# A change to a kernel

A Trainium2 kernel in Tile. Each change is traced through the code before it is run; then its result is given, and at the end why.

## The inputs

From the reference program:

~~~python
D_MODEL = 1024
BATCH = 1
SEQ = 1024
DEPTH = 2
N_A = max(1, DEPTH // 2)
N_B = DEPTH - N_A
D_CONV = D_MODEL
CONV_K = 3
N_HEADS = 16
HEAD_DIM = D_MODEL // N_HEADS
D_ATTN = N_HEADS * HEAD_DIM
Q_BLOCK = 128
EPS = 1e-6
DEPTH_2 = 1
HEAD_DIM_2 = 64
SWA_HEADS = 8
SWA_KV_HEADS = 2
SWA_GROUP = SWA_HEADS // SWA_KV_HEADS
WINDOW = 128
DIFF_HEADS = 4
DIFF_VDIM = 2 * HEAD_DIM_2
BLOCK = 128
D_FF = 2816
CONV_WIDTH = 3
RMS_EPS = 1e-6
NEG_INF = -1e30
SWA_Q = SWA_HEADS * HEAD_DIM_2
SWA_KV = SWA_KV_HEADS * HEAD_DIM_2
DIFF_QK = DIFF_HEADS * 2 * HEAD_DIM_2
DIFF_V = DIFF_HEADS * DIFF_VDIM
IN_COLS = SWA_Q + 2 * SWA_KV + 2 * DIFF_QK + DIFF_V + 2 * D_MODEL
_drawn_inputs = setup_inputs
def setup_inputs(seed=0):
    out = dict(first_inputs(seed))
    for name, value in second_inputs(seed + 1).items():
        if name != "x":
            out[name + "_2"] = value
    return out
def setup_inputs(seed=0):
    import zlib
    import numpy as np
    out = dict(_drawn_inputs(seed))
    spreads = {}
    factors = {'a_mod_b': 3.803,
     'a_norm_g': 3.612,
     'kv_mod_b': 8.0,
     'kv_norm_g': 8.0,
     'b_mod_b': 8.0,
     'b_norm_g': 8.0,
     'final_norm_g': 2.803,
     'norm1_g_2': 8.0,
     'swa_sinks_2': 200.0,
     'diff_subln_g_2': 45.981,
     'norm2_g_2': 8.0,
     'conv_b_2': 25.121,
     'final_g_2': 22.742}
    for name, (base, spread) in spreads.items():
        noise = np.random.default_rng([zlib.crc32(name.encode()), seed]).standard_normal(out[name].shape)
        drawn = base * np.exp(spread * noise) if base else spread * noise
        out[name] = __import__('jax').numpy.asarray(drawn.astype(out[name].dtype))
    for name, factor in factors.items():
        out[name] = (out[name] * factor).astype(out[name].dtype)
    return out
~~~

## The kernel

This version passes the check below. Parts that the changes do not touch are left out, as marked.

~~~python
from contextlib import ExitStack
import concourse.bass as bass
import concourse.tile as tile
from concourse import mybir
from concourse._compat import with_exitstack
from concourse.masks import make_identity
F32 = mybir.dt.float32
F32R = mybir.dt.float32r
BF16 = mybir.dt.bfloat16
ACTF = mybir.ActivationFunctionType
ALU = mybir.AluOpType
AX = mybir.AxisListType
D = 1024
S = 1024
HT = 512
NB = 8
NJ = 8
DFF = 2816
NF = DFF // 128
EPS = 1e-6
NEG = -1e30
LAM_INIT = 0.2
# ... lines 23 to 28 stand in the diff
        self.side = []
        self.busy = False
    def spawn(self, gen, delay=0.0):
        self.side.append([self.t + delay, gen])
    def _step(self, s):
        self.busy = True
# ... lines 35 to 40 left out
    def pe(self, us):
        self.t += us
        if self.busy:
            return
        while True:
            due = [s for s in self.side if s[0] <= self.t]
            if not due:
                return
            self._step(min(due, key=lambda s: s[0]))
    def until(self, cond):
        guard = 0
        while not cond():
# ... lines 53 to 55 left out
            s = min(self.side, key=lambda s: s[0])
# ... lines 57 to 71 left out
):
    nc = tc.nc
    mm = nc.tensor.matmul
    act = nc.scalar.activation
    vec = nc.vector
    sch = Sched()
    const = ctx.enter_context(tc.tile_pool(name="const", bufs=1))
    p4 = ctx.enter_context(tc.tile_pool(name="p4", bufs=N4))
    p2 = ctx.enter_context(tc.tile_pool(name="p2", bufs=N2))
    tp = ctx.enter_context(tc.tile_pool(name="tp", bufs=12))
# ... lines 82 to 85 left out
    def nm(s):
        uid[0] += 1
        return f"{s}_{uid[0]}"
    def big(shape, dt=F32, name="b"):
        return p4.tile([128] + shape, dt, tag="b4", name=nm(name))
    def sml(w=HT, dt=F32, name="s"):
        return p2.tile([128, w], dt, tag="s2", name=nm(name))
    def tiny(w, name="t"):
        return tp.tile([128, w], F32, tag="tn", name=nm(name))
    def bank(name="ps"):
        return pp.tile([128, HT], F32, tag="bk", name=nm(name))
    def f32(ap):
        return ap.bitcast(F32)
    class Piece:
        def __init__(self, w, k0, nk, c0, nc_):
            self.w, self.k0, self.nk, self.c0, self.nc = w, k0, nk, c0, nc_
            self.raw = self.h = self.l = None
        def view(self, t):
            return t[:, 0:self.nk * self.nc].rearrange("p (k c) -> p k c", k=self.nk)
        def load(self):
            self.raw = sml(self.nk * self.nc, name="wr")
            src = self.w[self.k0 * 128:(self.k0 + self.nk) * 128, self.c0:self.c0 + self.nc]
            nc.sync.dma_start(out=self.view(self.raw), in_=src.rearrange("(k p) c -> p k c", p=128))
        def split(self):
            n = self.nk * self.nc
            h = sml(n, F32R, "wh")
            nc.scalar.copy(out=h, in_=self.raw)
            lo = sml(n, F32R, "wl")
            vec.tensor_tensor(out=lo, in0=self.raw, in1=f32(h), op=ALU.subtract)
            self.h, self.l, self.raw = self.view(h), self.view(lo), None
    stream = []
    nload = [0]
    nsplit = [0]
    nused = [0]
    AHEAD_SPLIT = 3
    AHEAD_LOAD = 6
    def advance(n):
        while nload[0] < min(len(stream), n + AHEAD_LOAD):
            stream[nload[0]].load()
            nload[0] += 1
        while nsplit[0] < min(len(stream), n + AHEAD_SPLIT):
            stream[nsplit[0]].split()
            nsplit[0] += 1
    def use(pc):
# ... lines 130 to 133 left out
    def chunk(w, c0, nk=8, k0=0, width=128):
        per = HT // width
        return [Piece(w, k0 + i, min(per, nk - i), c0, width) for i in range(0, nk, per)]
    A = {}
    def act_tile(key, name="act"):
        t = big([2, HT], F32R, name)
        A[key] = t
        return t
    def split_to(key, src, h_from=None):
        t = big([2, HT], F32R, "act")
        nc.scalar.copy(out=t[:, 0, :], in_=src)
        vec.tensor_tensor(out=t[:, 1, :], in0=src, in1=f32(t[:, 0, :]), op=ALU.subtract)
        A[key] = t
    def drop(name, half=None):
        for k in [k for k in A if k[0] == name and (half is None or k[2] == half)]:
            del A[k]
    def proj(pieces, name, half, ps=None, k_off=0, first=True, last=True):
        if ps is None:
            ps = bank("pj")
        nk = sum(p.nk for p in pieces)
        k = 0
        for pc in pieces:
            use(pc)
            for i in range(pc.nk):
                key = (name, k_off + k, half)
# ... lines 159 to 167 left out
    def proj_tok(pieces, name, half, b, ps, c0):
        nk = sum(p.nk for p in pieces)
        k = 0
        for pc in pieces:
            use(pc)
            for i in range(pc.nk):
                key = (name, k, half)
                if key not in A:
                    sch.until(lambda: key in A)
                a = A[key]
                o = ps[:, c0:c0 + pc.nc]
                ah, al = a[:, 0, b * 128:(b + 1) * 128], a[:, 1, b * 128:(b + 1) * 128]
                mm(o, lhsT=ah, rhs=pc.h[:, i, :], start=k == 0, stop=False)
                mm(o, lhsT=ah, rhs=pc.l[:, i, :], start=False, stop=False)
                mm(o, lhsT=al, rhs=pc.h[:, i, :], start=False, stop=k == nk - 1)
                k += 1
                sch.pe(0.36)
    def lagged(jobs, lag):
        for p, _ in jobs:
# ... lines 187 to 195 left out
    def alone(jobs, half):
        for p, _ in jobs:
# ... lines 198 to 200 left out
                fn(half, p)
        return run
    ident = const.tile([128, 128], F32, name="ident")
    ones = const.tile([128, 128], F32, name="ones")
    identb = const.tile([128, 128], BF16, name="identb")
# ... lines 206 to 218 stand in the diff
            n = ap.shape[0] // 128
# ... lines 220 to 231 stand in the diff
            V[n] = t[:, 8 * i:8 * i + 8]
        return t
    mod_a = mod_names("a", ["a_sh", "a_sc", "a_gt"])
    mod_kv = mod_names("kv", ["kv_sh", "kv_sc"])
    mod_b = mod_names("b", ["b_sh", "b_sc", "b_gt"])
    mod_2 = mod_names("2", ["sh1", "sc1", "gt1", "sh2", "sc2", "gt2"])
    sc1 = const.tile([128, 8], F32, name="silu_c")
    sc2 = const.tile([128, 8], F32, name="silu_c2")
    GS = {}
    def make_gs(name, scale, g):
        t = const.tile([128, 8], F32, name=f"gs_{name}")
        vec.scalar_tensor_tensor(out=t, in0=V[scale], scalar=1.0, in1=V[g], op0=ALU.add, op1=ALU.mult)
        GS[name] = t
    def gemv_acc(w, c0, sc, q):
        acc = sml(name="acc")
        for k in range(8):
            wt = sml(name="mw")
            q.dma_start(out=wt, in_=w[k * 128:(k + 1) * 128, c0:c0 + HT])
            if k == 0:
                vec.tensor_scalar(out=acc, in0=wt, scalar1=sc[:, 0:1], scalar2=None, op0=ALU.mult)
            else:
# ... lines 253 to 277 stand in the diff
        vec.reciprocal(out=y, in_=y)
        t = tiny(width)
        vec.tensor_tensor(out=t, in0=y, in1=y, op=ALU.mult)
        vec.tensor_tensor(out=t, in0=t, in1=v, op=ALU.mult)
        vec.tensor_scalar(out=t, in0=t, scalar1=-0.5, scalar2=1.5, op0=ALU.mult, op1=ALU.add)
# ... lines 283 to 306 stand in the diff
    def norm_apply(xt, rb, gs, sh, key):
        t = sml(name="nt")
        vec.tensor_tensor(out=t, in0=xt, in1=rb, op=ALU.mult)
        act(out=t, in_=t, func=ACTF.Identity, scale=gs, bias=sh)
        split_to(key, t)
# ... lines 312 to 315 left out
    k_d = scratch("k_d", [8, 128, 2, S], F32R)
    v_d = scratch("v_d", [128, 8, D])
    q_d = scratch("q_d", [16, 128, S], F32R)
# ... lines 319 to 329 left out
    def store(dst, src):
        nc.gpsimd.dma_start(out=dst, in_=src)
    def hs(half):
        return slice(half * HT, (half + 1) * HT)
    flags = set()
    halo = const.tile([128, 8, 2], F32, name="halo")
    st_a = {}
    def job_a(j, which):
        c0 = {"b": 0, "c": D, "u": 2 * D, "z": 3 * D}[which] + j * 128
        def fn(half, pieces):
            ps = proj(pieces, "hA", half)
            st = st_a.setdefault((j, half), {})
# ... lines 342 to 371 left out
    def res_jobs(w, name, gate, x_dram, out_dram, done=None, extra_g=None, k0=0, nk=8):
        st = {}
        def job(j):
            def fn(half, pieces):
                xo = sml(name="xo")
                nc.sync.dma_start(out=xo, in_=x_dram[j, :, hs(half)])
                ps = proj(pieces, name, half)
                xn = sml(name="xn")
                vec.scalar_tensor_tensor(out=xn, in0=ps, scalar=V[gate][:, j:j + 1], in1=xo,
                                         op0=ALU.mult, op1=ALU.add)
                if out_dram is not None:
                    store(out_dram[j, :, hs(half)], xn)
                if done is not None:
                    s = st.setdefault(half, {"x": [], "acc": [None, None]})
                    s["x"].append(xn)
                    for a, g in enumerate([None, extra_g]):
                        if a and g is None:
                            continue
                        sq = sml(name="sq")
                        act(out=sq, in_=xn, func=ACTF.Square, scale=V[g][:, j:j + 1] if g else 1.0)
                        if j == 0:
                            s["acc"][a] = sq
                        else:
                            vec.tensor_tensor(out=s["acc"][a], in0=s["acc"][a], in1=sq, op=ALU.add)
                if j == 7:
                    drop(name, half)
                    if done is not None:
                        sch.spawn(done(half, st.pop(half)))
# ... lines 400 to 416 stand in the diff
    def consume_kv(half, rb, xs):
        RB[half] = rb
        for j in range(NJ):
            norm_apply(xs[j], rb, GS["kv"][:, j:j + 1], V["kv_sh"][:, j:j + 1], ("hkv", j, half))
            xs[j] = None
            if j % 2:
                yield 1.0
        flags.add(("rb", half))
    def hb_side(half):
        while ("rb", half) not in flags:
            yield 2.0
        for j in range(NJ):
            t = sml(name="xb")
            nc.sync.dma_start(out=t, in_=x1_d[j, :, hs(half)])
            yield 3.0
            norm_apply(t, RB[half], GS["b"][:, j:j + 1], V["b_sh"][:, j:j + 1], ("hb", j, half))
            yield 3.0
        del RB[half]
    def keep_k(k_dst):
        def post(ps, half):
            kh, kl = sml(dt=F32R, name="kh"), sml(dt=F32R, name="kl")
            nc.scalar.copy(out=kh, in_=ps)
            vec.tensor_tensor(out=kl, in0=ps, in1=f32(kh), op=ALU.subtract)
# ... lines 440 to 442 left out
    def keep_q(q_dst, h0):
        def post(ps, half):
            for h in range(2):
                hi = slice(64 * h, 64 * h + 64)
                lo = slice(64 - 64 * h, 128 - 64 * h)
# ... lines 448 to 453 left out
    def job(w, c0, name, post, end=None):
# ... lines 455 to 459 left out
    def job_v(w, c0, name, v_dst, v0, end=None):
        def fn(half, pieces):
            for b2 in range(2):
# ... lines 463 to 465 left out
                vt = sml(name="vt")
# ... lines 467 to 471 left out
        return chunk(w, c0, width=256), fn
    def flag(name):
        return lambda half: flags.add((name, half))
    def wait(name):
        while name not in flags:
            yield 0.5
    def load_k(k_src, h, lo, hi):
        n = hi - lo
        if n <= HT:
            both = big([2, HT], F32R, "kd")
            ts = [both[:, 0, :], both[:, 1, :]]
        else:
            ts = [big([D], F32R, "kd") for _ in range(2)]
        for a in range(2):
            for r in range(2):
                nc.gpsimd.dma_start(out=f32(ts[a][64 * r:64 * r + 64, 0:n]),
                                    in_=f32(k_src[64 * h:64 * h + 64, a, lo:hi]))
        return ts
    def load_q(q_src, h0, half):
        t = big([2, HT], F32R, "qs")
        nc.gpsimd.dma_start(out=f32(t), in_=f32(q_src[h0:h0 + 2, :, hs(half)].rearrange("h p s -> p h s")))
        return t
    def load_v(v_src, c0, nb):
        t = wide(nb * 128, name="vp")
        nc.gpsimd.dma_start(out=t[:, 0:nb * 128].rearrange("p (b c) -> p b c", b=nb),
                            in_=v_src[:, 0:nb, c0:c0 + 128])
        return t
    def wide(w, dt=F32, name="w"):
        return sml(HT, dt, name) if w <= HT else big([2 * HT], dt, name)
    CUTS = {1: [(0, 256)], 2: [(0, 256)], 3: [(0, 384)], 4: [(0, 512)], 5: [(0, 384), (384, 640)],
            6: [(0, 384), (384, 768)], 7: [(0, 512), (512, 896)], 8: [(0, 512), (512, 1024)]}
    def turn(src, n):
        dst = wide(n * 128, name="aT")
        for b0 in range(0, n, 4):
            b1 = min(n, b0 + 4)
            ps = bank("tr")
            for b in range(b0, b1):
                nc.tensor.transpose(out=ps[:, (b - b0) * 128:(b - b0 + 1) * 128],
                                    in_=src[:, b * 128:(b + 1) * 128], identity=ident)
            nc.scalar.copy(out=dst[:, b0 * 128:b1 * 128], in_=ps[:, 0:(b1 - b0) * 128])
        sch.pe(0.113 * n)
        return dst
    def fetched(loads, keys, need, fetch, gap, ahead=1):
        for n, key in enumerate(keys):
# ... lines 516 to 521 stand in the diff
        for s in range(n + 3):
            if s < n:
                got[s] = yield from front(*units[s])
            if 0 <= s - 2 < n:
# ... lines 526 to 544 stand in the diff
                om, be = both[:, 0, :], both[:, 1, :]
            else:
                om, be = big([D], name="om"), big([D], name="be")
            for c0, c1 in CUTS[n]:
                ps = bank("z")
                o = ps[:, 0:c1 - c0]
                diag = c0 <= w - 128 < c1
                mm(o, lhsT=qb, rhs=kk[0][:, c0:c1], start=True, stop=False)
                mm(o, lhsT=qb, rhs=kk[1][:, c0:c1], start=False, stop=not diag)
                if diag:
                    mm(ps[:, w - 128 - c0:w - c0], lhsT=identb, rhs=maskb, start=False, stop=True)
# ... lines 556 to 558 left out
                sch.pe((c1 - c0) * 2 / 2400 + 0.06)
# ... lines 560 to 568 left out
        st = {}
        def back(aT, p, i, h):
            st[h] = aT
            if h == 0:
                return
            n = i + 1
# ... lines 575 to 581 stand in the diff
                       lhsT=vt[:, kb * 128 + 64 * hh:kb * 128 + 64 * hh + 64],
                       rhs=st[hh][:, kb * 128:(kb + 1) * 128], start=kb == 0, stop=kb == n - 1)
            sch.pe(0.24 * n)
            if i % 4 == 3:
                o = sml(name="o")
# ... lines 587 to 594 stand in the diff
        flags.add(("stick", half))
    def job_z(p, half_end):
        def post(ps, half):
            t = sml(name="z")
            act(out=t, in_=ps, func=ACTF.Sigmoid)
            vec.tensor_tensor(out=t, in0=t, in1=ps, op=ALU.mult)
            store(z_d[p, :, hs(half)], t)
        return job(b_w_qz[0], D + p * 128, "hb", post, half_end)
    def ob_load(half, every=0.0):
        for p in range(8):
            o, z = sml(name="ol"), sml(name="zl")
            nc.sync.dma_start(out=o, in_=o_d[p, :, hs(half)])
            nc.sync.dma_start(out=z, in_=z_d[p, :, hs(half)])
            vec.tensor_tensor(out=o, in0=o, in1=z, op=ALU.mult)
# ... lines 609 to 625 stand in the diff
            vec.scalar_tensor_tensor(out=x3, in0=x3, scalar=V["fin_g"][:, j:j + 1], in1=rb2,
                                     op0=ALU.mult, op1=ALU.mult)
            store(x3_d[j, :, hs(half)], x3)
            norm_apply(x3, rb3, GS["1"][:, j:j + 1], V["sh1"][:, j:j + 1], ("h1", j, half))
            s["x"][j] = None
# ... lines 631 to 635 left out
    def post_va(ps, half):
        t = sml(name="va")
        nc.scalar.copy(out=t, in_=ps)
        pt = bank("vat")
        for b in range(4):
            nc.tensor.transpose(out=pt[:, b * 128:(b + 1) * 128], in_=t[:, b * 128:(b + 1) * 128], identity=ident)
        if half == 0:
            vas[0] = big([8, 128], name="vas")
        vec.tensor_copy(out=vas[0][:, 4 * half:4 * half + 4, :].rearrange("p b c -> p (b c)"), in_=pt)
    def job_gate(a, j, end=None):
        def post(ps, half):
            t = sml(name="gt")
            act(out=t, in_=ps, func=ACTF.Tanh, scale=0.5)
            store(g_d[a, j, :, hs(half)], t)
        return job(w_in, (C_GA, C_GD)[a] + j * 128, "h1", post, end)
    cst2 = {}
    def swa(half, rho):
        yield from wait(("qa", half))
        D2, SL, SINK = cst2["D2"], cst2["SL"], cst2["SINK"]
        lo = 0 if half == 0 else 384
        loads = {"done": set()}
        kks = {}
        def fetch(t):
            g = t // 2
            if g not in kks:
                kks[g] = load_k(ka_d[0], g, lo, (half + 1) * HT)
# ... lines 662 to 669 stand in the diff
            b0 = 0 if n else 128
            for h in range(2):
                o = ps[:, 256 * h:256 * h + 256]
                qb = q[:, h, (n % 4) * 128:(n % 4 + 1) * 128]
                mm(o, lhsT=qb, rhs=kk[0][:, k0:k0 + 256], start=True, stop=False)
                mm(o, lhsT=qb, rhs=kk[1][:, k0:k0 + 256], start=False, stop=False)
                mm(o, lhsT=SL[:, 2 * t + h, :], rhs=D2[:, b0:b0 + 256], start=False, stop=True)
            sch.pe(0.66)
            mx = tiny(2)
            vec.tensor_reduce(out=mx, in_=ps.rearrange("p (h k) -> p h k", h=2), axis=AX.X, op=ALU.max)
            sk = SINK[:, 2 * t:2 * t + 2]
            vec.tensor_tensor(out=mx, in0=mx, in1=sk, op=ALU.max)
            es = tiny(2)
            vec.tensor_tensor(out=es, in0=sk, in1=mx, op=ALU.subtract)
            nmx = tiny(2)
            vec.tensor_scalar(out=nmx, in0=mx, scalar1=-1.0, scalar2=None, op0=ALU.mult)
            act(out=es, in_=es, func=ACTF.Exp)
            p = sml(name="p")
            l = tiny(2)
            for h in range(2):
                act(out=p[:, 256 * h:256 * h + 256], in_=ps[:, 256 * h:256 * h + 256], func=ACTF.Exp,
                    bias=nmx[:, h:h + 1], accum_out=l[:, h:h + 1])
            vec.tensor_tensor(out=l, in0=l, in1=es, op=ALU.add)
# ... lines 693 to 702 left out
        st = {}
# ... lines 704 to 724 left out
        yield from pipelined([(t, n) for t in range(4) for n in range(4 * half, 4 * half + 4)], front, middle, back)
        if half == 1:
            vas.clear()
    def diff(half, rho):
        DD, SL, NLAM, G08 = cst2["DD"], cst2["SL"], cst2["NLAM"], cst2["G08"]
        nk = (half + 1) * HT
        loads = {"done": set()}
        def fetch(h):
            return ([load_k(kd_d[h], m, 0, nk) for m in range(2)], load_q(qd_d, 2 * h, half),
                    load_v(vd_d, h * 128, nk // 128))
        vts = {}
        sch.spawn(fetched(loads, range(4), lambda h: ("qd", h, half), fetch, 1.0, 1 - half))
        def softmax(h, i, m):
            n = i + 1
            w = n * 128
            kk, q = loads[h][0][m], loads[h][1]
            qb = q[:, m, (i % 4) * 128:(i % 4 + 1) * 128]
            cuts = CUTS[n] if n > 1 else [(0, 128)]
            nmx = tiny(2)
            pss = []
            for a, (c0, c1) in enumerate(cuts):
                ps = bank("z")
                o = ps[:, 0:c1 - c0]
                mm(o, lhsT=qb, rhs=kk[0][:, c0:c1], start=True, stop=False)
                mm(o, lhsT=qb, rhs=kk[1][:, c0:c1], start=False, stop=False)
                d0 = D - w + c0
                mm(o, lhsT=SL[:, 2 * h + 1, :], rhs=DD[:, d0:d0 + c1 - c0], start=False, stop=True)
                sch.pe((c1 - c0) * 3 / 2400)
                vec.tensor_reduce(out=nmx[:, a:a + 1], in_=o, axis=AX.X, op=ALU.max, negate=True)
                pss.append((o, c0, c1))
# ... lines 755 to 757 left out
            l = tiny(2)
            for a, (o, c0, c1) in enumerate(pss):
                act(out=p[:, c0:c1], in_=o, func=ACTF.Exp, bias=nmx[:, 0:1], accum_out=l[:, a:a + 1])
            if len(pss) == 2:
                vec.tensor_tensor(out=l[:, 0:1], in0=l[:, 0:1], in1=l[:, 1:2], op=ALU.add)
            vec.reciprocal(out=l[:, 0:1], in_=l[:, 0:1])
            if m == 1:
# ... lines 765 to 772 stand in the diff
            yield rho * 0.16 * n
            vec.tensor_scalar(out=p0[:, 0:w], in0=p0[:, 0:w], scalar1=l0[:, 0:1], scalar2=None, op0=ALU.mult)
            p1, l1 = softmax(h, i, 1)
            vec.scalar_tensor_tensor(out=p0[:, 0:w], in0=p1[:, 0:w], scalar=l1[:, 0:1], in1=p0[:, 0:w],
                                     op0=ALU.mult, op1=ALU.add)
            if i % 4 == 3:
                vts[h] = loads.pop(h)[2]
                loads["done"].add(h)
            yield rho * 0.16 * n
            return p0
        def middle(p0, h, i):
            aT = turn(p0, i + 1)
            yield rho * 0.12 * (i + 1)
# ... lines 786 to 795 stand in the diff
            st["n"] = st.get("n", 0) + 1
            if st["n"] == 4:
                flags.add(("attn2", half))
        def back(aT, h, i):
            n = i + 1
            if i % 4 == 0:
                st["po"] = bank("o")
            po = st["po"]
            vt = vts[h] if h in vts else loads[h][2]
            for kb in range(n):
                mm(po[:, (i % 4) * 128:(i % 4 + 1) * 128], lhsT=vt[:, kb * 128:(kb + 1) * 128],
                   rhs=aT[:, kb * 128:(kb + 1) * 128], start=kb == 0, stop=kb == n - 1)
            sch.pe(0.22 * n)
            if i % 4 == 3:
                o = sml(name="od")
                nc.scalar.copy(out=o, in_=po)
                sq = sml(name="sq")
                act(out=sq, in_=po, func=ACTF.Square)
                sch.spawn(sub_norm(h, o, sq))
                del st["po"]
                del vts[h]
            yield rho * 0.22 * n
        yield from pipelined([(h, i) for h in range(4) for i in range(4 * half, 4 * half + 4)], front, middle, back)
    def job_br(j):
        def fn(half, pieces):
            ta, td = sml(name="ta"), sml(name="td")
# ... lines 822 to 852 left out
    def job_up(f, which, name, k):
        c0 = f * 128 + (DFF if which == "g" else 0)
        def fn(half, pieces):
            ps = proj(pieces, "h2", half)
            if which == "a":
# ... lines 858 to 866 left out
                else:
                    hl = fhalo[:, f, :]
                    stt(out=t[:, 0:1], in0=hl[:, 1:2], scalar=w1, in1=t[:, 0:1], op0=ALU.mult, op1=ALU.add)
                    stt(out=t[:, 0:2], in0=hl, scalar=w0, in1=t[:, 0:2], op0=ALU.mult, op1=ALU.add)
                act(out=t, in_=t, func=ACTF.Gelu)
                st_f[f, half] = t
            else:
# ... lines 874 to 876 left out
                if f == NF - 1:
                    drop("h2", half)
        return chunk(w_up_2[0], c0), fn
    def consume_out(half, rb, xs):
        for j in range(NJ):
            vec.scalar_tensor_tensor(out=xs[j], in0=xs[j], scalar=V["out_g"][:, j:j + 1], in1=rb,
                                     op0=ALU.mult, op1=ALU.mult)
        for b in range(4):
            t = big([D], name="y")
            for g in range(2):
                ps = bank("yt")
                for j in range(4):
                    nc.tensor.transpose(out=ps[:, j * 128:(j + 1) * 128],
                                        in_=xs[4 * g + j][:, b * 128:(b + 1) * 128], identity=ident)
                if g:
                    vec.tensor_copy(out=t[:, 512:1024], in_=ps)
                else:
                    nc.scalar.copy(out=t[:, 0:512], in_=ps)
            sch.pe(0.9)
            r0 = half * HT + b * 128
            nc.sync.dma_start(out=out[r0:r0 + 128, :], in_=t)
# ... lines 898 to 903 stand in the diff
        return [job_z(p, (lambda half: drop("hb", half)) if p == 7 else None) for p in range(8)]
    run_a = lagged([job_a(j, w) for j in range(NJ) for w in ("u", "c", "z", "b")], 2)
# ... lines 906 to 912 stand in the diff
    bo = res_jobs(b_w_out[0], "oB", "b_gt", x1_d, None, done_b, extra_g="fin_g")
    run_z1 = alone(jobs_z(), 1)
    run_bo0 = alone(bo, 0)
    def jobs_c1():
        js = [job(w_in, C_KA, "h1", keep_k(ka_d[0])), job(w_in, C_VA, "h1", post_va)]
        js += [job(w_in, C_QA + t * 128, "h1", keep_q(qa_d, 2 * t), flag("qa") if t == 3 else None) for t in range(4)]
        js += [job_v(w_in, C_VD + g * 256, "h1", vd_d, g * 256) for g in range(2)]
        for h in range(4):
            js.append(job(w_in, C_KD + h * 128, "h1", keep_k(kd_d[h])))
            js.append(job(w_in, C_QD + h * 128, "h1", keep_q(qd_d, 2 * h),
                          lambda half, h=h: flags.add(("qd", h, half))))
        return js
    ga = [job_gate(0, j) for j in range(8)]
    gd = [job_gate(1, j, (lambda half: drop("h1", half)) if j == 7 else None) for j in range(8)]
    run_c0 = alone([job_gate(0, j) for j in range(8)] + jobs_c1(), 0)
    run_bo1 = alone(bo2 := [(chunk(b_w_out[0], j * 128), fn) for j, (_, fn) in enumerate(bo)], 1)
    run_gd0 = alone([job_gate(1, j, (lambda half: drop("h1", half)) if j == 7 else None) for j in range(8)], 0)
# ... lines 930 to 934 left out
    run_wo1 = alone([(chunk(w_out_2[0], j * 128), fn) for j, (_, fn) in enumerate(wo)], 1)
# ... lines 936 to 938 left out
    for g, nf in enumerate((8, 7, 7)):
        name = f"act{g}"
        for k in range(nf):
            ffn.append(job_up(f0 + k, "a", name, k))
            ffn.append(job_up(f0 + k, "g", name, k))
        last = g == 2
        ffn += res_jobs(w_down_2[0], name, "gt2", xs_d[g], xs_d[g + 1],
                        norm_side(consume_out) if last else None, k0=f0, nk=nf)
        f0 += nf
    run_ffn = lagged(ffn, 2)
    with tc.manual_schedule():
# ... lines 950 to 956 stand in the diff
        def load_x(half):
            for b in range(4 * half, 4 * half + 4):
                t = big([D], name="xk")
                nc.sync.dma_start(out=t, in_=x[0, b * 128:(b + 1) * 128, :])
                xk.append(t)
        def x_half(half):
            ss = tiny(4)
# ... lines 964 to 970 stand in the diff
                xr.append(t)
            nts = []
            for j in range(NJ):
                for src, which in ((xk, 0), (xr, 1)):
                    ps = bank("xt")
                    for b in range(4):
                        nc.tensor.transpose(out=ps[:, b * 128:(b + 1) * 128],
                                            in_=src[4 * half + b][:, j * 128:(j + 1) * 128], identity=ident)
                    t = sml(name="xT")
                    if which == 0:
                        nc.scalar.copy(out=t, in_=ps)
                        store(xT_d[j, :, hs(half)], t)
                    else:
                        vec.tensor_copy(out=t, in_=ps)
                        nts.append(t)
            return nts
        def to_h(nts, half):
            for j in range(NJ):
                act(out=nts[j], in_=nts[j], func=ACTF.Identity, scale=GS["a"][:, j:j + 1],
                    bias=V["a_sh"][:, j:j + 1])
# ... lines 991 to 998 stand in the diff
        load_x(1)
        nts = x_half(1)
        to_h(nts, 1)
        del xk, xr, nts
        def mods_1():
            yield from gemv_side(a_mod_w[0], 2 * D, 3 * D, sc1, mod_a, V["a_mod_b"], 2.0)
            yield from gemv_side(kv_mod_w, 0, 2 * D, sc1, mod_kv, V["kv_mod_b"], 2.0)
            make_gs("kv", "kv_sc", "kv_g")
            yield from gemv_side(b_mod_w[0], 0, 3 * D, sc1, mod_b, V["b_mod_b"], 2.0)
# ... lines 1008 to 1017 stand in the diff
            make_gs("1", "sc1", "n1_g")
            make_gs("2", "sc2", "n2_g")
            vec.tensor_scalar(out=V["gt1"], in0=V["gt1"], scalar1=0.5, scalar2=None, op0=ALU.mult)
            flags.add("mods_2")
        def consts_2():
            D2 = sml(384, F32R, name="D2")
            DD = big([D], F32R, name="DD")
            SL = big([8, 128], F32R, name="SL")
            t = sml(name="d2")
# ... lines 1027 to 1034 left out
            for a in range(2):
                t = sml(name="dd")
                nc.gpsimd.iota(t, pattern=[[1, HT]], base=a * HT - 896, channel_multiplier=-1,
                               allow_small_or_imprecise_dtypes=True)
                nc.gpsimd.affine_select(out=t, in_=t, compare_op=ALU.is_ge, fill=NEG, base=896 - a * HT,
                                        pattern=[[-1, HT]], channel_multiplier=1)
# ... lines 1041 to 1050 stand in the diff
            vec.tensor_copy(out=bc, in_=ps[:, 0:264])
            sm = const.tile([128, 12], F32, name="lam")
            vec.tensor_copy(out=sm[:, 4:12], in_=bc[:, 0:8])
            pr = sml(name="pr")
            vec.tensor_tensor(out=pr[:, 0:64], in0=bc[:, 8:72], in1=bc[:, 72:136], op=ALU.mult)
            vec.tensor_tensor(out=pr[:, 64:128], in0=bc[:, 136:200], in1=bc[:, 200:264], op=ALU.mult)
            vec.tensor_reduce(out=sm[:, 0:2], in_=pr[:, 0:128].rearrange("p (a d) -> p a d", a=2), axis=AX.X, op=ALU.add)
            act(out=sm[:, 0:2], in_=sm[:, 0:2], func=ACTF.Exp)
            vec.tensor_tensor(out=sm[:, 2:3], in0=sm[:, 1:2], in1=sm[:, 0:1], op=ALU.subtract)
            vec.tensor_scalar(out=sm[:, 2:3], in0=sm[:, 2:3], scalar1=LAM_INIT, scalar2=None, op0=ALU.subtract)
            g8 = const.tile([128, 1], F32, name="g08")
# ... lines 1062 to 1068 stand in the diff
            yield from swa(0, 1.0)
            yield from diff(0, 1.0)
            yield from swa(1, 1.0)
            yield from diff(1, 1.0)
        def sides():
            yield from mods_1()
        sch.spawn(mods_1())
        run_a()
        sch.until(lambda: "mods_1" in flags)
        run_ao()
        sch.spawn(hb_side(0), 30.0)
        sch.spawn(hb_side(1), 80.0)
        sch.spawn(mods_2())
        run_k()
        run_v()
        sch.spawn(attention())
# ... lines 1085 to 1087 left out
        sch.until(lambda: ("stick", 0) in flags)
        sch.spawn(ob_load(0))
        sch.until(lambda: "mods_2" in flags)
        run_bo0()
        sch.spawn(consts_2())
        run_c0()
        sch.until(lambda: ("stick", 1) in flags)
        sch.spawn(ob_load(1))
        run_bo1()
        run_gd0()
        sch.until(lambda: ("attn2", 0) in flags)
# ... lines 1099 to 1101 left out
        sch.until(lambda: ("attn2", 1) in flags)
        sch.spawn(h2_side())
# ... lines 1104 to 1113 left out
def kernel(**inputs):
# ... lines 1115 to 1121 left out
    for name in _INS:
        a = _np.ascontiguousarray(inputs[name])
        arrays[f"in_{name}_dram"] = a
        args.append(nc.dram_tensor(f"in_{name}_dram", a.shape, _mybir.dt.from_np(a.dtype), kind="ExternalInput").ap())
    for i, (shape, dtype) in enumerate(_OUTS):
        dt = _mybir.dt.from_np(_np.dtype(dtype))
        args.append(nc.dram_tensor(f"out_{i}_dram", shape, dt, kind="ExternalOutput").ap())
# ... lines 1129 to 1132 left out
~~~

## The check

Each version is built for the chip and then run in the instruction-level simulator with its race detector on. The run must end, and the outputs must be finite and agree with the reference within bounds. A version can fail by a data race, a semaphore race, a deadlock, NaN or inf, wrong values, a read of memory that it has not written, or a refusal by the build. The simulator fills memory that was never written with NaN and refuses most reads of bytes that still belong to an earlier tile. Tile gives a tile its slot at its first write; tiles of one tag take their slots in the order in which the code first writes them, while other ready work may be reordered; a deadlock over slots is found when the kernel is built.

## Change 1, to the kernel above

~~~diff
--- before.py
+++ after.py
@@ -23,6 +23,7 @@
 N4 = 32
 N2 = 36
 W2 = 520
+FETCH = 16.0
 class Sched:
     def __init__(self):
         self.t = 0.0
@@ -206,13 +207,15 @@
     maskb = const.tile([128, 128], BF16, name="maskb")
     make_identity(nc, ident)
     vec.memset(ones, 1.0)
+    onesr = const.tile([128, 128], F32R, name="onesr")
+    vec.tensor_copy(out=onesr, in_=ones)
     vec.tensor_copy(out=identb, in_=ident)
     vec.memset(maskb, 0.0)
     nc.gpsimd.affine_select(out=maskb, in_=maskb, compare_op=ALU.is_ge, fill=NEG, base=-1,
                             pattern=[[-1, 128]], channel_multiplier=1)
     V = {}
     def load_vectors(items, tag):
-        rows = p2.tile([128, 128], F32, tag="s2", name=nm("rows"))
+        rows = sml(128, name="rows")
         r = 0
         where = {}
         for name, ap in items:
@@ -220,12 +223,14 @@
             nc.sync.dma_start(out=rows[r:r + n, :], in_=ap.rearrange("(r p) -> r p", p=128))
             where[name] = (r, n)
             r += n
-        ps = bank("vt")
-        nc.tensor.transpose(out=ps[:, 0:r], in_=rows[0:r, :], identity=ident[0:r, 0:r])
-        t = const.tile([128, r], F32, name=f"vec{tag}")
-        vec.tensor_copy(out=t, in_=ps[:, 0:r])
-        for name, (r0, n) in where.items():
-            V[name] = t[:, r0:r0 + n]
+        def turn_rows():
+            ps = bank("vt")
+            nc.tensor.transpose(out=ps[:, 0:r], in_=rows[0:r, :], identity=ident[0:r, 0:r])
+            t = const.tile([128, r], F32, name=f"vec{tag}")
+            vec.tensor_copy(out=t, in_=ps[:, 0:r])
+            for name, (r0, n) in where.items():
+                V[name] = t[:, r0:r0 + n]
+        return turn_rows
     def mod_names(group, names):
         t = const.tile([128, 8 * len(names)], F32, name=f"mod_{group}")
         for i, n in enumerate(names):
@@ -253,25 +258,38 @@
                 vec.scalar_tensor_tensor(out=acc, in0=wt, scalar=sc[:, k:k + 1], in1=acc,
                                          op0=ALU.mult, op1=ALU.add)
             yield acc
-    def gemv_direct(w, c0, sc, dst, bias):
-        for acc in gemv_acc(w, c0, sc, nc.sync):
-            pass
-        ps = bank("gv")
-        for b in range(4):
-            mm(ps[:, b:b + 1], lhsT=acc[:, b * 128:(b + 1) * 128], rhs=ones[:, 0:1], start=True, stop=True)
+    def parts(src):
+        hi, lo = sml(dt=F32R, name="hi"), sml(dt=F32R, name="lo")
+        nc.scalar.copy(out=hi, in_=src)
+        vec.tensor_tensor(out=lo, in0=src, in1=f32(hi), op=ALU.subtract)
+        return hi, lo
+    def total(hl):
+        ps = bank("sm")
+        mm(ps, lhsT=onesr, rhs=hl[0], start=True, stop=False)
+        mm(ps, lhsT=onesr, rhs=hl[1], start=False, stop=True)
+        sch.pe(0.45)
+        return ps
+    def columns(ps, dst):
+        t = sml(name="dg")
+        vec.tensor_tensor(out=t.rearrange("p (b c) -> p b c", b=4), in0=ps.rearrange("p (b c) -> p b c", b=4),
+                          in1=ident.unsqueeze(1).to_broadcast([128, 4, 128]), op=ALU.mult)
+        vec.tensor_reduce(out=dst, in_=t.rearrange("p (b c) -> p b c", b=4), axis=AX.X, op=ALU.add)
+    def gemv_end(acc, c0, dst, bias, wait):
+        hl = parts(acc)
+        yield wait
+        ps = total(hl)
         j = c0 // 128
-        vec.tensor_tensor(out=dst[:, j:j + 4], in0=ps[:, 0:4], in1=bias[:, j:j + 4], op=ALU.add)
+        columns(ps, dst[:, j:j + 4])
+        vec.tensor_tensor(out=dst[:, j:j + 4], in0=dst[:, j:j + 4], in1=bias[:, j:j + 4], op=ALU.add)
     def gemv_side(w, c_lo, c_hi, sc, dst, bias, every):
+        end = None
         for c0 in range(c_lo, c_hi, HT):
-            for acc in gemv_acc(w, c0, sc, nc.sync):
+            for k, acc in enumerate(gemv_acc(w, c0, sc, nc.sync)):
+                if k == 3 and end:
+                    yield from end
                 yield every
-            ps = bank("gv")
-            for b in range(4):
-                mm(ps[:, b:b + 1], lhsT=acc[:, b * 128:(b + 1) * 128], rhs=ones[:, 0:1], start=True, stop=True)
-            sch.pe(1.7)
-            j = c0 // 128
-            vec.tensor_tensor(out=dst[:, j:j + 4], in0=ps[:, 0:4], in1=bias[:, j:j + 4], op=ALU.add)
-            yield 0.0
+            end = gemv_end(acc, c0, dst, bias, 3.0)
+        yield from end
     def rstd_of(v, width):
         y = tiny(width)
         act(out=y, in_=v, func=ACTF.Sqrt)
@@ -283,24 +301,26 @@
         r = tiny(width)
         vec.tensor_tensor(out=r, in0=y, in1=t, op=ALU.mult)
         return r
-    def token_sums(accs, n):
-        ps = bank("st")
-        for a, acc in enumerate(accs):
+    def mean_eps(ps, n):
+        v = tiny(4)
+        columns(ps, v)
+        vec.tensor_scalar(out=v, in0=v, scalar1=1.0 / n, scalar2=EPS, op0=ALU.mult, op1=ALU.add)
+        return v
+    def spread(r):
+        rh = tp.tile([128, 4], F32R, tag="tr", name=nm("rh"))
+        vec.tensor_copy(out=rh, in_=r)
+        rl = tiny(4)
+        vec.tensor_tensor(out=rl, in0=r, in1=f32(rh), op=ALU.subtract)
+        res = []
+        for src in (f32(rh), rl):
+            dg = sml(dt=F32R, name="dg")
             for b in range(4):
-                mm(ps[:, 4 * a + b:4 * a + b + 1], lhsT=acc[:, b * 128:(b + 1) * 128], rhs=ones[:, 0:1],
-                   start=True, stop=True)
-            sch.pe(1.7)
-        return ps
-    def spread(r, c0=0):
-        dg = sml(name="dg")
-        for b in range(4):
-            vec.tensor_scalar(out=dg[:, b * 128:(b + 1) * 128], in0=ident, scalar1=r[:, c0 + b:c0 + b + 1],
-                              scalar2=None, op0=ALU.mult)
-        return dg
+                vec.tensor_scalar(out=dg[:, b * 128:(b + 1) * 128], in0=ident, scalar1=src[:, b:b + 1],
+                                  scalar2=None, op0=ALU.mult)
+            res.append(dg)
+        return res
     def spread_mm(dg):
-        ps = bank("rb")
-        mm(ps, lhsT=ones, rhs=dg, start=True, stop=True)
-        sch.pe(0.9)
+        ps = total(dg)
         rb = sml(name="rb")
         nc.scalar.copy(out=rb, in_=ps)
         return rb
@@ -400,17 +420,13 @@
             return chunk(w, j * 128, nk=nk, k0=k0), fn
         return [job(j) for j in range(NJ)]
     RB = {}
-    def mean_eps(ps, c0, n):
-        v = tiny(4)
-        vec.tensor_scalar(out=v, in0=ps[:, c0:c0 + 4], scalar1=1.0 / n, scalar2=EPS, op0=ALU.mult, op1=ALU.add)
-        return v
     def norm_side(consume):
         def done(half, s):
-            yield 2.0
-            ps = token_sums(s["acc"][0:1], D)
+            hl = parts(s["acc"][0])
             s["acc"] = None
-            dg = spread(rstd_of(mean_eps(ps, 0, D), 4))
             yield 3.0
+            dg = spread(rstd_of(mean_eps(total(hl), D), 4))
+            yield 4.0
             rb = spread_mm(dg)
             yield from consume(half, rb, s["x"])
         return done
@@ -516,6 +532,10 @@
             while (need(key) not in flags) or (n > ahead and keys[n - ahead - 1] not in loads["done"]):
                 yield gap
             loads[key] = fetch(key)
+            loads["t", key] = sch.t + FETCH
+    def arrived(loads, key):
+        while key not in loads or sch.t < loads["t", key]:
+            yield 0.5
     def pipelined(units, front, middle, back):
         n = len(units)
         got = {}
@@ -526,19 +546,24 @@
                 got[s - 2] = yield from middle(got[s - 2], *units[s - 2])
             if 0 <= s - 3 < n:
                 yield from back(got.pop(s - 3), *units[s - 3])
+    stick_in = {}
+    def stick_fetch(half):
+        nk = (half + 1) * HT
+        kv, qs = {"done": set()}, {"done": set()}
+        stick_in[half] = kv, qs
+        def fetch(p):
+            return [load_k(k_d[p], h, 0, nk) for h in range(2)], load_v(v_d, p * 128, nk // 128)
+        sch.spawn(fetched(kv, range(8), lambda p: ("v", half), fetch, 2.0))
+        sch.spawn(fetched(qs, range(8), lambda p: ("q", p, half), lambda p: load_q(q_d, 2 * p, half), 2.0))
     def stick(half, rho):
         nk = (half + 1) * HT
-        loads = {"done": set()}
-        def fetch(p):
-            return ([load_k(k_d[p], h, 0, nk) for h in range(2)], load_q(q_d, 2 * p, half),
-                    load_v(v_d, p * 128, nk // 128))
-        sch.spawn(fetched(loads, range(8), lambda p: ("q", p, half), fetch, 2.0))
+        kv, qs = stick_in[half]
         def front(p, i, h):
-            while p not in loads:
-                yield 0.5
+            yield from arrived(kv, p)
+            yield from arrived(qs, p)
             n = i + 1
             w = n * 128
-            kk, q = loads[p][0][h], loads[p][1]
+            kk, q = kv[p][0][h], qs[p]
             qb = q[:, h, (i % 4) * 128:(i % 4 + 1) * 128]
             if w <= HT:
                 both = big([2, HT], name="ob")
@@ -575,7 +600,7 @@
             if i % 4 == 0:
                 st["po"] = bank("o")
             po = st["po"]
-            vt = loads[p][2]
+            vt = kv[p][1]
             for kb in range(n):
                 for hh in range(2):
                     mm(po[64 * hh:64 * hh + 64, (i % 4) * 128:(i % 4 + 1) * 128],
@@ -587,8 +612,9 @@
                 vec.tensor_copy(out=o, in_=po)
                 store(o_d[p, :, hs(half)], o)
                 st.clear()
-                del loads[p]
-                loads["done"].add(p)
+                del kv[p], qs[p]
+                kv["done"].add(p)
+                qs["done"].add(p)
             yield rho * 0.24 * n
         yield from pipelined([(p, i, h) for p in range(8) for i in range(4 * half, 4 * half + 4) for h in range(2)],
                              front, middle, back)
@@ -609,17 +635,19 @@
             split_to(("oB", p, half), o)
             yield every
     def done_b(half, s):
-        yield 2.0
-        ps = token_sums(s["acc"], D)
+        hl, hl3 = parts(s["acc"][0]), parts(s["acc"][1])
         s["acc"] = None
-        r2 = rstd_of(mean_eps(ps, 0, D), 4)
+        yield 3.5
+        r2 = rstd_of(mean_eps(total(hl), D), 4)
+        s3 = tiny(4)
+        columns(total(hl3), s3)
         v3 = tiny(4)
         vec.tensor_tensor(out=v3, in0=r2, in1=r2, op=ALU.mult)
-        vec.tensor_tensor(out=v3, in0=v3, in1=ps[:, 4:8], op=ALU.mult)
+        vec.tensor_tensor(out=v3, in0=v3, in1=s3, op=ALU.mult)
         vec.tensor_scalar(out=v3, in0=v3, scalar1=1.0 / D, scalar2=EPS, op0=ALU.mult, op1=ALU.add)
         d2 = spread(r2)
         d3 = spread(rstd_of(v3, 4))
-        yield 4.0
+        yield 7.0
         rb2, rb3 = spread_mm(d2), spread_mm(d3)
         for j in range(NJ):
             x3 = s["x"][j]
@@ -662,8 +690,7 @@
             return kks[g], load_q(qa_d, 2 * t, half)
         sch.spawn(fetched(loads, range(4), lambda t: ("qa", half), fetch, 2.0))
         def front(t, n):
-            while t not in loads:
-                yield 0.5
+            yield from arrived(loads, t)
             kk, q = loads[t]
             ps = bank("z")
             k0 = max(0, n - 1) * 128 - lo
@@ -765,8 +792,7 @@
                 vec.tensor_tensor(out=l[:, 0:1], in0=l[:, 0:1], in1=NLAM, op=ALU.mult)
             return p, l
         def front(h, i):
-            while h not in loads:
-                yield 0.5
+            yield from arrived(loads, h)
             n = i + 1
             w = n * 128
             p0, l0 = softmax(h, i, 0)
@@ -786,10 +812,10 @@
             return aT
         st = {}
         def sub_norm(h, o, sq):
-            yield 1.5
-            ps = token_sums([sq], 128)
-            dg = spread(rstd_of(mean_eps(ps, 0, 128), 4))
+            hl = parts(sq)
             yield 3.0
+            dg = spread(rstd_of(mean_eps(total(hl), 128), 4))
+            yield 4.0
             rb = spread_mm(dg)
             vec.scalar_tensor_tensor(out=o, in0=o, scalar=G08[:, 0:1], in1=rb, op0=ALU.mult, op1=ALU.mult)
             split_to(("od", h, half), o)
@@ -898,6 +924,9 @@
             yield 0.5
     def endq(p):
         return lambda half: flags.add(("q", p, half))
+    def end_v(half):
+        drop("hkv", half)
+        flags.add(("v", half))
     def jobs_q():
         return [job(b_w_qz[0], p * 128, "hb", keep_q(q_d, 2 * p), endq(p)) for p in range(8)]
     def jobs_z():
@@ -906,7 +935,7 @@
     run_ao = lagged(res_jobs(a_w_out[0], "yA", "a_gt", xT_d, x1_d, norm_side(consume_kv)), 2)
     run_k = lagged([job(w_kv, p * 128, "hkv", keep_k(k_d[p])) for p in range(8)], 2)
     run_v = lagged([job_v(w_kv, D + g * 256, "hkv", v_d, g * 256,
-                          (lambda half: drop("hkv", half)) if g == 3 else None) for g in range(4)], 0)
+                          end_v if g == 3 else None) for g in range(4)], 0)
     qz = [j for pair in zip(jobs_q(), jobs_z()) for j in pair]
     run_qz0 = alone(qz, 0)
     run_q1 = alone(jobs_q(), 1)
@@ -950,7 +979,7 @@
         load_vectors([("c", c[0]), ("a_mod_b", a_mod_b[0]), ("a_g", a_norm_g[0]),
                       ("a_conv", a_conv_w[0].rearrange("k d -> (k d)")), ("kv_mod_b", kv_mod_b),
                       ("kv_g", kv_norm_g), ("b_mod_b", b_mod_b[0]), ("b_g", b_norm_g[0]),
-                      ("fin_g", final_norm_g)], "a")
+                      ("fin_g", final_norm_g)], "a")()
         act(out=sc1, in_=V["c"], func=ACTF.Silu)
         xk = []
         xr = []
@@ -964,7 +993,9 @@
             for b in range(4):
                 j = big([D], name="xj")
                 act(out=j, in_=xk[4 * half + b], func=ACTF.Square, accum_out=ss[:, b:b + 1])
-            r = rstd_of(mean_eps(ss, 0, D), 4)
+            v = tiny(4)
+            vec.tensor_scalar(out=v, in0=ss, scalar1=1.0 / D, scalar2=EPS, op0=ALU.mult, op1=ALU.add)
+            r = rstd_of(v, 4)
             for b in range(4):
                 t = big([D], name="xr")
                 vec.tensor_scalar(out=t, in0=xk[4 * half + b], scalar1=r[:, b:b + 1], scalar2=None, op0=ALU.mult)
@@ -991,8 +1022,8 @@
                 split_to(("hA", j, half), nts[j])
         load_x(0)
         nts = x_half(0)
-        for c0 in range(0, 2 * D, HT):
-            gemv_direct(a_mod_w[0], c0, sc1, mod_a, V["a_mod_b"])
+        for _ in gemv_side(a_mod_w[0], 0, 2 * D, sc1, mod_a, V["a_mod_b"], 0.0):
+            pass
         make_gs("a", "a_sc", "a_g")
         to_h(nts, 0)
         advance(0)
@@ -1008,10 +1039,13 @@
             make_gs("b", "b_sc", "b_g")
             flags.add("mods_1")
         def mods_2():
-            load_vectors([("b_ada", b_ada_2[0]), ("n1_g", norm1_g_2[0]), ("n2_g", norm2_g_2[0]),
+            t1 = load_vectors([("b_ada", b_ada_2[0]), ("n1_g", norm1_g_2[0]), ("n2_g", norm2_g_2[0]),
                           ("out_g", final_g_2), ("c2", c_2[0]), ("sub_g", diff_subln_g_2[0]),
                           ("f_cb", conv_b_2[0])], "b")
-            load_vectors([("f_conv", conv_w_2[0].rearrange("k d -> (k d)"))], "c")
+            t2 = load_vectors([("f_conv", conv_w_2[0].rearrange("k d -> (k d)"))], "c")
+            yield 20.0
+            t1()
+            t2()
             act(out=sc2, in_=V["c2"], func=ACTF.Silu)
             yield 1.0
             yield from gemv_side(w_ada_2[0], 0, 6 * D, sc2, mod_2, V["b_ada"], 2.0)
@@ -1041,10 +1075,10 @@
                 vec.tensor_copy(out=DD[:, a * HT:(a + 1) * HT], in_=t)
             for h in range(8):
                 vec.tensor_scalar(out=SL[:, h, :], in0=ident, scalar1=2.0 ** -(h + 1), scalar2=None, op0=ALU.mult)
-            yield 1.0
             row = sml(name="row")
             nc.sync.dma_start(out=row[0:1, 0:8], in_=swa_sinks_2)
             nc.sync.dma_start(out=row[0:1, 8:264], in_=diff_lambda_2.rearrange("l a d -> l (a d)"))
+            yield 10.0
             ps = bank("row")
             mm(ps[:, 0:264], lhsT=ones[0:1, :], rhs=row[0:1, 0:264], start=True, stop=True)
             bc = sml(264, name="bc")
@@ -1062,7 +1096,9 @@
             vec.tensor_scalar(out=g8, in0=V["sub_g"], scalar1=1.0 - LAM_INIT, scalar2=None, op0=ALU.mult)
             cst2.update(D2=D2, DD=DD, SL=SL, SINK=sm[:, 4:12], NLAM=sm[:, 2:3], G08=g8)
         def attention():
+            stick_fetch(0)
             yield from stick(0, 1.3)
+            stick_fetch(1)
             yield from stick(1, 1.3)
             while not cst2:
                 yield 1.0
~~~

### Trace

1. Hunks in order.
- `FETCH = 16.0`: Python delay constant.
- `onesr`: new const F32R [128,128], copied from `ones`.
- `load_vectors`: `rows` via `sml(128)`; transpose deferred into `turn_rows`.
- `gemv_direct` removed; `parts`, `total`, `columns`, `gemv_end` added (tags s2, bk); `gemv_side` defers each block's end.
- `token_sums` removed; `mean_eps` uses `columns`; `spread` gives two F32R tiles, new tag "tr" in `tp`; `spread_mm` calls `total`.
- `norm_side`, `done_b`, `sub_norm`: `parts` then `total`, new delays.
- `fetched` records an arrival time; `arrived` added.
- `stick_fetch` splits loads into `kv` (flag "v") and `qs` (flag "q"); `stick`, `swa`, `diff` use `arrived`.
- `end_v` sets ("v", half).
- `x_half` inlines the mean; first gemv goes through `gemv_side`.
- `mods_2` waits 20 before turning; `consts_2` yields after the `row` DMAs; `attention` calls `stick_fetch`.

2. Is `total` plus `columns` the old column sum? `mm(ps, lhsT=onesr, rhs=hl[0], start=True)` then `rhs=hl[1], start=False` give ps[m,n] = Σ_p acc[p,n] for every m, 512 fp32 columns, one bank, one group. The two matmuls are adjacent on TensorE, and `sch.pe` comes after `stop=True`. `columns` multiplies by `ident` broadcast over b and reduces over c: dst[p,b] = ps[p, 128b+p], the sum of column 128b+p. The old matmul gave ps[m,b] = Σ_p acc[p,128b+m], the same value. For c0=0, 512, 1536: j=0, 4, 12, so `dst[:, 12:16]` ends inside the 24 columns of `mod_a`.

3. Operands. `columns` takes one PSUM input (`ps`) and one SBUF input; the Trainium skill, "PSUM — Partial Sum Buffer", allows VectorE at most one PSUM tensor input, which holds. The broadcast step 0 is on a free dim; dim 0 stays the partition. `tensor_reduce` writes a 4-column slice, then the bias add reads it on the same engine; Tile places that wait. `onesr`, `hi`, `lo`, `rh` and `dg` are each written by an engine under dtype F32R, so every F32R matmul operand that this change adds has an F32R producer; both operands of `total` are F32R and K=M=128. `onesr` is written right after `vec.memset(ones, 1.0)`, before the schedule. Scalars `src[:, b:b+1]` are fp32 views, 4-byte aligned.

4. Precision. `lo = src - hi` is rounded again to F32R, so the pair carries roughly twice the F32R mantissa; 1.0 is exact. In `spread`, dg0 = ident·rh is exact and dg1 = ident·rl rounds only the residue; `total(dg)` yields rh+rl broadcast over partitions, that is r per token. The large gain factors scale values, not relative error.

5. Deferred `gemv_end`. A generator runs nothing until iterated. Block 0: `end=None`, eight accumulations, then `end` is created holding acc0. Block 1: `gemv_acc` makes a fresh `acc`; at k=3 `yield from end` runs `parts(acc0)`, which is complete. Arguments `acc`, `c0` were bound at creation. After the last block `yield from end` flushes it, so `make_gs("a", ...)` follows the write of columns 12:16, and `mods_1` flags come after its flush. The synchronous `for _ in gemv_side(...)` calls `sch.pe` with no side work spawned yet.

6. `turn_rows`. The closure reads `r` and `where` of its own call at final values. In `mods_2`, V["c2"], V["b_ada"], V["sub_g"] exist only after 20 units. `act(... V["c2"])` follows `t1(); t2()`; `done_b` and `consts_2` come after `sch.until("mods_2" in flags)`. The later jobs are built earlier, but their `V[gate]` lookups sit inside `fn`. `yield 20.0` holds two `rows` slots and no bank. The f_conv item has 66 rows, within 128.

7. `done_b`. `parts` of acc[0] and acc[1] are taken before `s["acc"] = None`; `extra_g="fin_g"` makes acc[1] exist. `s3` equals the old `ps[:, 4:8]`. Each `total` bank of `hl` and `hl3` is read by `columns` at once and freed.

8. Does the earlier kv fetch read unwritten DRAM? `attention` is spawned after `run_k(); run_v()`, so all stores to `k_d` and `v_d` for both halves are issued before `stick_fetch(0)` can run. `load_v` reads blocks 0:4 or 0:8. The store's completion is ordered by Tile's dependency on the scratch tensor, not by the shared gpsimd queue. `qs` keeps the ("q", p, half) flag. Whether `job_v` calls `end(half)` is left out; `end_v` replaces a lambda of the same signature in that position.

9. Is there a Python-level stall? With `ahead=1`: n=0,1 fetch freely; n=2 waits for key 0 in "done", set in `back` at i%4==3, h=1, three stages behind `front`. Front reaches p=2 eight units after p=0's last front, so "done" is already set. `arrived` needs `sch.t` to pass t+16. `pe` advances it, also from side work. Inside `until`, the earliest side entry is chosen at line 56; the line that moves `self.t` is left out, as is the guard limit. `arrived` costs about 32 polls of 0.5 per wait. In `diff` half 1, `ahead=0`: key h waits for h-1 in "done", set in `front` at i%4==3, so no cycle. Entries ("t", key) never collide with integer keys, and `loads.pop(h)` leaves them harmlessly.

10. Slot pressure, tag s2 (36). At `done_b`: 8 `xn`, 4 parts (the two acc die after `parts`), later 4 `dg` plus 2 `rb`; stream pieces hold about 3 raw and 6–8 split; attention holds small tiles in half 0. The peak is about 8+6+11 = 25 before attention's share and `hb`. A slot is released after its last reader, and each new tile's readers (`total`, `columns`) are issued a few units later. A cycle needs all 36 held by tiles whose readers sit behind the blocked write; the printed lines do not show that count. Tag b4 (32): at most two keys ahead, as before; kv for half 1 (4+1 tiles per key, 10 tiles) now can be held before q arrives, beside 8–16 activation tiles. Tight but not shown to exceed.

11. Tag tn (12): `done_b` makes v, y, t, r2, s3, v3, rl, y, t, r, rl: short-lived, all dead before `yield 7.0`. Tag "tr" adds 12 small slots and `onesr` 512 B per partition. Pools: 32×4096 = 131072 plus 36×2048 = 73728 gives 204800 B, or 205952 with W2=520 words; the limit is about 212992, leaving 7040 for const and tiny pools. Const holds `ident`, `ones` 1024, two bf16 512, vectors and mods about 1600, `halo`/`fhalo` about 240; growth is 512 + 12×32 = 896. The estimate stays under; the full list is left out.

12. `consts_2`: `row` is written on [0:1, 0:264] and the matmul reads exactly that after the yield.

13. Weighing. No certain fault appears in the printed lines. Possible ones, by order met: a build refusal on space or on an F32R operand, then a slot deadlock from added s2 and earlier b4 holdings. The riskiest new access is the early `load_k`/`load_v` read of `k_d`, `v_d`, closed by `sch.spawn(attention())` standing after `run_v()`. The version is expected to pass.

Verdict before the run: it passes the check (chance of passing: 66 in 100).

### Result

The version deadlocked.

~~~text
DeadlockException: Deadlock detected!
Tile lo_792_3906 (needed by I-3908, InstTensorTensor from kernel.py::264) is waiting for a slot of tag 's2' of pool 'p2' (bufs=36); all of that tag's slots are held by hi_791_3905, sq_698_3418, sq_722_3540, wh_740_3625, wh_743_3643, wh_754_3703, wh_757_3721, wh_768_3781, wh_771_3799, wh_782_3859, wh_785_3877, wl_741_3627, wl_744_3645, wl_755_3705, wl_758_3723, wl_769_3783, wl_772_3801, wl_783_3861, wl_786_3879, wr_770_3797, wr_781_3857, wr_784_3875, xn_697_3415, xn_707_3459, xn_717_3504, xn_721_3537, xn_731_3581, xn_735_3614, xn_745_3659, xn_749_3692, xn_759_3737, xn_763_3770, xn_773_3815, xn_ [cut]
If the tiles on a line above must be live at the same time, raise bufs= for their tag or give some of them another tag.
  line 1165, in kernel: with _tile.TileContext(nc) as tc:
~~~

## Trying a fix

`lo_792` finds all 36 `s2` slots held; the list is cut after `xn_`. In `run_ao`, `lagged(..., 2)` still keeps both halves: two sums (`sq_698`, `sq_722`), eight split pairs, three `wr`, `hi_791`, and 11 printed `xn`. Counting names gives the likely rest: `xn_777`, `xn_787`, `xo_789`. Half 0 thus has eight `xn`, half 1 five. Its job 5 has issued three matmuls when `done` runs. The old `yield 2.0` came before any new tile; the change makes `parts` first, so two tiles are asked for while job 5's weights `wh_740` and `wl_741` and the sum are live. A repair can ask after that projection. Raising `N2` would add 2080 bytes a slot, so delaying is preferred; `done_b` and `sub_norm` share the slip.

~~~diff
--- before.py
+++ after.py
@@ -263,9 +263,10 @@
         nc.scalar.copy(out=hi, in_=src)
         vec.tensor_tensor(out=lo, in0=src, in1=f32(hi), op=ALU.subtract)
-        return hi, lo
+        return [hi, lo]
     def total(hl):
         ps = bank("sm")
         mm(ps, lhsT=onesr, rhs=hl[0], start=True, stop=False)
         mm(ps, lhsT=onesr, rhs=hl[1], start=False, stop=True)
+        hl.clear()
         sch.pe(0.45)
         return ps
@@ -423,4 +424,5 @@
     def norm_side(consume):
         def done(half, s):
+            yield 6.0
             hl = parts(s["acc"][0])
             s["acc"] = None
@@ -636,5 +638,7 @@
             yield every
     def done_b(half, s):
-        hl, hl3 = parts(s["acc"][0]), parts(s["acc"][1])
+        yield 2.0
+        hl = parts(s["acc"].pop(0))
+        hl3 = parts(s["acc"].pop(0))
         s["acc"] = None
         yield 3.5
@@ -813,4 +817,5 @@
         st = {}
         def sub_norm(h, o, sq):
+            yield 1.5
             hl = parts(sq)
             yield 3.0
~~~

After six units, half 1's job 5 should be over: its last two weight slots are free and one `xn` is added, so about 34 are held and `hi`, `lo` make 36. The pair's last read in `total` makes room for the two `dg`. The likely peak is 36. No space is added. The risks are the length of a projection, which rests on left-out lines, and a later `s2` or `b4` deadlock in attention, where `done_b` and the earlier loads add tiles. Chance of passing: 62 in 100.

The patched version passed the check.

The run confirms that the patch cures the deadlock; it was not run on a chip. It does not show which hunk was needed: `hl.clear()` and the delays in `done_b` and `sub_norm` were not tested alone. The message prints 33 of the 36 holders; the other three, the try's three matmuls and the fitness of `6.0` are inferred, the last two from left-out lines. The patch gives up the early start of `parts` in `norm_side`. `gemv_end` still calls `parts(acc)` before its yield, with `acc` live.

## Why change 1 failed

The rule comes from the message: a tag with `bufs=36` cannot give a 37th tile a slot while all 36 are held.

Inside `tc.manual_schedule()` the last reads of the running projection's weights stand behind `total(hl)` in TensorE's order, and `total` needs `lo`, the tile of the blocked write.

Before the change, `token_sums` read the accumulator directly as `lhsT` and took no `s2` slot; the first new `s2` tile was the one `dg` of `spread`, after `yield 2.0`.

On a chip. The build stops while the instructions are being ordered, so no program exists and nothing reaches a chip.

The trace in hindsight. Step 10 asked the right question at the wrong site. It counted "At `done_b`: 8 `xn`" and "The peak is about 8+6+11 = 25", taking `done_b` as the worst case without checking. `done_b` runs under `alone`, one half at a time.

No step counted `norm_side` under `lagged(..., 2)`, which comes earlier. There `s["x"].append(xn)` keeps tiles of both halves, and the split tiles number 16 rather than "6–8".

Step 13 named a slot deadlock among the possible faults, but expected a pass without that count. Step 9's "eight units" is nine (unit 7 to unit 16); its conclusion stands. The patched version keeps the new sums and asks for the two tiles later, so the two tiles can be had within the 36 slots.

To carry over. When a change adds tiles to a shared tag, count that tag's live tiles at every caller. Start with the caller where two halves overlap and prefetched pieces are kept for both, and count at the moment when the new tiles are first written.
